# A change to a kernel

A Trainium2 kernel in Tile. Each change is traced through the code before it is run; then its result is given, and at the end why.

## The inputs

From the reference program:

~~~python
D_MODEL = 2048
BATCH = 1
SEQ = 256
DEPTH = 1
CHUNK = 64
PLE_DIM = 256
D_CONV = D_MODEL
CONV_WIDTH = 3
RET_HEADS = 8
RET_DK = D_MODEL // RET_HEADS
RET_DV = 2 * RET_DK
RET_QK = RET_HEADS * RET_DK
RET_V = RET_HEADS * RET_DV
D_FF = -(-8 * D_MODEL // (3 * 256)) * 256
ROPE_BASE = 10000.0
EPS = 1e-6
SPLITS = (D_CONV, D_CONV, D_CONV, RET_QK, RET_QK, RET_V, RET_V, D_MODEL, D_MODEL)
N_IN = sum(SPLITS)
kernel_name = "hybrid_shortconv_retention_block"
_first_inputs = setup_inputs
_narrow_inputs = setup_inputs
_drawn_inputs = setup_inputs
def setup_inputs(seed: int = 0) -> dict:
    key = jax.random.key(seed)
    ks = jax.random.split(key, 18)
    f32 = jnp.float32
    def w(k, shape, fan_in):
        return jax.random.normal(k, shape, f32) * (fan_in ** -0.5)
    def gain(k, shape):
        return 1.0 + 0.01 * jax.random.normal(k, shape, f32)
    return {
        "x": jax.random.normal(ks[0], (BATCH, SEQ, D_MODEL), f32),
        "p": jax.random.normal(ks[1], (DEPTH, BATCH, SEQ, PLE_DIM), f32),
        "g_mix": gain(ks[2], (DEPTH, D_MODEL)),
        "w_in": w(ks[3], (DEPTH, D_MODEL, N_IN), D_MODEL),
        "conv_w": w(ks[4], (DEPTH, CONV_WIDTH, D_CONV), CONV_WIDTH),
        "w_conv_out": w(ks[5], (DEPTH, D_CONV, D_MODEL), D_CONV),
        "g_ret": gain(ks[6], (DEPTH, RET_V)),
        "w_ret_out": w(ks[7], (DEPTH, RET_V, D_MODEL), RET_V),
        "w_o": w(ks[8], (DEPTH, D_MODEL, D_MODEL), D_MODEL),
        "g_ffn": gain(ks[9], (DEPTH, D_MODEL)),
        "w_ffn_in": w(ks[10], (DEPTH, D_MODEL, 2 * D_FF), D_MODEL),
        "w_ffn_out": w(ks[11], (DEPTH, D_FF, D_MODEL), D_FF),
        "g_ple": gain(ks[12], (DEPTH, D_MODEL)),
        "w_ple_gate": w(ks[13], (DEPTH, D_MODEL, D_MODEL), D_MODEL),
        "w_ple_proj": w(ks[14], (DEPTH, PLE_DIM, D_MODEL), PLE_DIM),
        "g_final": gain(ks[15], (D_MODEL,)),
    }
def setup_inputs(seed=0):
    import zlib
    import numpy as np
    out = dict(_first_inputs(seed))
    spreads = {}
    factors = {}
    for name, (base, spread) in spreads.items():
        noise = np.random.default_rng([zlib.crc32(name.encode()), seed]).standard_normal(out[name].shape)
        drawn = base * np.exp(spread * noise) if base else spread * noise
        out[name] = __import__('jax').numpy.asarray(drawn.astype(out[name].dtype))
    for name, factor in factors.items():
        out[name] = (out[name] * factor).astype(out[name].dtype)
    return out
def setup_inputs(seed=0):
    out = dict(_narrow_inputs(seed))
    wider = {'g_mix': 6.05, 'g_ret': 12.0, 'g_ffn': 10.32, 'g_ple': 12.0, 'g_final': 6.19}
    for name, times in wider.items():
        mean = out[name].mean()
        out[name] = (mean + times * (out[name] - mean)).astype(out[name].dtype)
    return out
def setup_inputs(seed=0):
    import zlib
    import numpy as np
    out = dict(_drawn_inputs(seed))
    spreads = {}
    factors = {'g_ple': 3.283}
    for name, (base, spread) in spreads.items():
        noise = np.random.default_rng([zlib.crc32(name.encode()), seed]).standard_normal(out[name].shape)
        drawn = base * np.exp(spread * noise) if base else spread * noise
        out[name] = __import__('jax').numpy.asarray(drawn.astype(out[name].dtype))
    for name, factor in factors.items():
        out[name] = (out[name] * factor).astype(out[name].dtype)
    return out
~~~

## The kernel

This version passes the check below. Parts that the changes do not touch are left out, as marked.

~~~python
from contextlib import ExitStack
from functools import partial
import numpy as np
import concourse.bass as bass
import concourse.tile as tile
from concourse import mybir
from concourse._compat import with_exitstack
from concourse.masks import make_identity
F32 = mybir.dt.float32
F32R = mybir.dt.float32r
AF = mybir.ActivationFunctionType
ALU = mybir.AluOpType
P = 128
D = 2048
S = 256
NT = S // P
PLE = 256
HEADS = 8
DK = 256
DV = 512
CHUNK = 64
D_FF = 5632
EPS = 1e-6
ROPE_BASE = 10000.0
W = 512
KG = 4
NBLK = 30
FAST3 = (False, True, False, True, False, True, False, False)
FAST2 = (False, True, False, True, False, False, False, False)
FAST4 = (False, True, False, True, True, False, True, False)
C_B, C_C, C_V = 0, D, 2 * D
C_Q, C_K = 3 * D, 4 * D
C_RV = 5 * D
C_RG = C_RV + HEADS * DV
C_GC = C_RG + HEADS * DV
C_GR = C_GC + D
G_MIX, G_FFN, G_PLE, G_CONV, G_RET = 0, 16, 32, 48, 96
def shape_constants():
    f32 = np.float32
    half = DK // 2
    inv = np.power(f32(ROPE_BASE), -np.arange(half, dtype=f32) / f32(half)).astype(f32)
    ang = np.arange(S, dtype=f32)[:, None] * inv[None, :]
    rope = np.stack([np.cos(ang), np.sin(ang)], axis=1).astype(f32)
    gamma = 1.0 - 2.0 ** (-5.0 - np.arange(HEADS))
    n, m = np.arange(S)[None, :], np.arange(S)[:, None]
    decay = np.power(gamma[:, None, None], np.abs(n - m)[None].astype(np.float64))
    decay = decay * (m // CHUNK <= n // CHUNK)[None] * DK**-0.5
    masks = np.concatenate([decay[:, :P, :P], decay[:, :P, :]], axis=2).astype(f32)
    return np.ascontiguousarray(rope), np.ascontiguousarray(masks)
# ... lines 50 to 72 left out
):
    nc = tc.nc
    PSUM = bass.MemoryType.PSUM
    const = ctx.enter_context(tc.tile_pool(name="const", bufs=1))
    small = ctx.enter_context(tc.tile_pool(name="small", bufs=2))
    blk_pool = ctx.enter_context(tc.tile_pool(name="blk", bufs=NBLK))
    diff_pool = ctx.enter_context(tc.tile_pool(name="diff", bufs=4))
    raw_pool = ctx.enter_context(tc.tile_pool(name="raw", bufs=3))
    part_pool = ctx.enter_context(tc.tile_pool(name="part", bufs=6))
    ps_pool = ctx.enter_context(tc.tile_pool(name="ps", bufs=8, space=PSUM))
    dram_pool = ctx.enter_context(tc.tile_pool(name="dram", bufs=1, space=bass.MemoryType.DRAM))
    x_v = x[0].rearrange("(t p) n -> p t n", p=P)
    out_v = out[0].rearrange("(t p) n -> p t n", p=P)
    def blk(shape, dtype, name):
        return blk_pool.tile(shape, dtype, tag="blk", name=name)
    def aux(name):
        return ps_pool.tile([P, 2, S], F32, tag="ps", name=name)
    def bank(name):
        return ps_pool.tile([P, W], F32, tag="ps", name=name)
    waiting = []
    def later(groups, fn):
        waiting.append([groups, fn])
    def group_done():
        for item in waiting:
            item[0] -= 1
        while waiting and min(item[0] for item in waiting) <= 0:
            i = next(i for i, item in enumerate(waiting) if item[0] <= 0)
            waiting.pop(i)[1]()
    gains = const.tile([P, P], F32, name="gains")
    gains_in = small.tile([P, P], F32, name="gains_in", bufs=1)
    mix_in = small.tile([G_FFN, P], F32, name="mix_in", bufs=1)
    nc.sync.dma_start(out=mix_in, in_=g_mix[0].rearrange("(c p) -> c p", p=P))
    ident = const.tile([P, P], F32, name="ident")
    make_identity(nc, ident)
    minus_half = const.tile([P, NT], F32, name="minus_half")
    nc.vector.memset(minus_half, -0.5)
    warm = small.tile([P, NT], F32, name="warm", bufs=1)
    nc.scalar.activation(out=warm, in_=minus_half, func=AF.Sigmoid)
    warm_ps = aux("warm_ps")
    for i in range(16):
        nc.tensor.transpose(out=warm_ps[:, 0, :P], in_=ident, identity=ident)
    def transposed(src, j0, name):
        pt = aux(name)
        for t in range(NT):
            for j in range(2):
                nc.tensor.transpose(
                    out=pt[:, j, t * P : (t + 1) * P],
                    in_=src[:, t, (j0 + j) * P : (j0 + j + 1) * P],
                    identity=ident,
                )
        return pt
    def transposed_split(src, name, gain=None, wide=W, forms=None, tiles=None):
        nk = wide // P
        hi = blk([P, nk, S], F32R, f"{name}_hi")
        lo = blk([P, nk, S], F32R, f"{name}_lo")
        for j0 in range(0, nk, 2):
            pt = transposed(src, j0, f"{name}_t{j0}")
            a = form_source(f"{name}_{j0}") if forms is not None and any(forms[1][len(forms[0]) :]) else None
            if gain is None:
                nc.scalar.copy(out=hi[:, j0 : j0 + 2, :], in_=pt)
                nc.vector.tensor_tensor(
                    out=lo[:, j0 : j0 + 2, :], in0=pt, in1=hi[:, j0 : j0 + 2, :].bitcast(F32), op=ALU.subtract
                )
            else:
                for j in range(2):
                    g = gains[:, gain + j0 + j : gain + j0 + j + 1]
                    nc.scalar.activation(out=hi[:, j0 + j, :], in_=pt[:, j, :], func=AF.Copy, scale=g)
                    nc.vector.scalar_tensor_tensor(
                        out=lo[:, j0 + j, :],
                        in0=pt[:, j, :],
                        scalar=g,
                        in1=hi[:, j0 + j, :].bitcast(F32),
                        op0=ALU.mult,
                        op1=ALU.subtract,
                    )
                    if a is not None:
                        nc.scalar.activation(out=a[:, j, :], in_=pt[:, j, :], func=AF.Copy, scale=g)
            if forms is not None:
                further_forms(a, *forms, f"{name}_{j0}")
        turned = [(hi[:, j, :], lo[:, j, :]) for j in range(nk)]
        if tiles is not None:
            tiles.append((hi, lo))
        return turned
    t1, t2 = slice(0, P), slice(P, 2 * P)
    def further_forms(a, forms, fast, name):
        i = len(forms)
        if not any(fast[i:]):
            forms.append(None)
            return
        stt = nc.vector.scalar_tensor_tensor
        tt = nc.vector.tensor_tensor
        n = 4 if fast[i] else 2
        mix = small.tile([P, 4, P], F32, tag="form_m", name=f"{name}_m", bufs=1)[:, :n, :]
        if fast[i]:
            a11, a12, a21, a22 = a[:, 0, t1], a[:, 1, t1], a[:, 0, t2], a[:, 1, t2]
            stt(out=mix[:, 0, :], in0=a21, scalar=-1.0, in1=a22, op0=ALU.mult, op1=ALU.subtract)
            stt(out=mix[:, 1, :], in0=mix[:, 0, :], scalar=-1.0, in1=a11, op0=ALU.mult, op1=ALU.subtract)
            tt(out=mix[:, 2, :], in0=a11, in1=a21, op=ALU.subtract)
            tt(out=mix[:, 3, :], in0=a12, in1=mix[:, 1, :], op=ALU.subtract)
            more = blk([P, 2, 4, P], F32R, f"{name}_s")
        else:
            tt(out=mix, in0=a[:, :, t1], in1=a[:, :, t2], op=ALU.subtract)
            more = diff_pool.tile([P, 2, 2, P], F32R, tag="diff", name=f"{name}_d")
        nc.scalar.copy(out=more[:, 0], in_=mix)
        tt(out=more[:, 1], in0=mix, in1=more[:, 0].bitcast(F32), op=ALU.subtract)
        forms.append([(more[:, 0, k, :], more[:, 1, k, :]) for k in range(n)])
    def form_source(name):
        return small.tile([P, 2, S], F32, tag="form_a", name=f"{name}_a", bufs=1)
    def thrice(ps, stat, mov, first, last):
        (xh, xl), (wh, wl) = stat, mov
        nc.tensor.matmul(out=ps, lhsT=xh, rhs=wh, start=first, stop=False)
        nc.tensor.matmul(out=ps, lhsT=xh, rhs=wl, start=False, stop=False)
        nc.tensor.matmul(out=ps, lhsT=xl, rhs=wh, start=False, stop=last)
    def plain_group(lhs, w, k0, c1, c2, name):
        ps = [[bank(f"{name}_ps{c}{t}") for t in range(NT)] for c in range(2)]
        n = D // P
        for k in range(0, n, 2):
            ws = halves(load_pair(w, k0 + k, c1, c2, f"{name}_{k}"), f"{name}_{k}")
            for j in range(2):
                xh, xl = lhs[k0 + k + j]
                for c in range(2):
                    for t, ts in enumerate((t1, t2)):
                        thrice(ps[c][t], (xh[:, ts], xl[:, ts]), ws[2 * c + j], k == j == 0, k + j == n - 1)
            group_done()
        return ps
    def product_group(lhs, forms, fast, w, c1, c2, name):
        last_fast = max(i for i, f in enumerate(fast) if f)
        left = {p: 0 for p in range(1, 9)}
        for i, f in enumerate(fast):
            for p in (1, 2, 3, 4, 5, 6, 7) if f else (2, 4, 3, 5) if i < last_fast else (2, 4, 3, 8):
                left[p] += 1 if f else 2
        total, banks = dict(left), {}
        def add(p, stat, mov):
            if p not in banks:
                banks[p] = bank(f"{name}_p{p}")
            thrice(banks[p], stat, mov, left[p] == total[p], left[p] == 1)
            left[p] -= 1
        tt = nc.vector.tensor_tensor
        ca = blk([P, NT, W], F32, f"{name}_ca")
        cb = blk([P, NT, W], F32, f"{name}_cb")
        for i, f in enumerate(fast):
            rows = w[2 * i * P : 2 * (i + 1) * P, :].rearrange("(c p) n -> p c n", p=P)
            raw = raw_pool.tile([P, 4, W], F32, tag="raw", name=f"{name}_raw{i}")
            nc.sync.dma_start(out=raw[:, 1:3, :], in_=rows[:, :, c1 : c1 + W])
            nc.sync.dma_start(out=raw[:, 0:4:3, :], in_=rows[:, :, c2 : c2 + W])
            blocks = lhs[2 * i : 2 * i + 2]
            (a11, a21), (a12, a22) = ([(h[:, t], l[:, t]) for t in (t1, t2)] for h, l in blocks)
            if f:
                b11, b21, b22 = halves(raw[:, 1:4, :], f"{name}_b{i}")
                hi, lo = (part_pool.tile([P, 4, W], F32R, tag="part", name=f"{name}_t{i}_{x}") for x in ("hi", "lo"))
                tt(out=raw[:, 1, :], in0=raw[:, 1, :], in1=raw[:, 0, :], op=ALU.subtract)
                tt(out=raw[:, 0, :], in0=raw[:, 3, :], in1=raw[:, 0, :], op=ALU.subtract)
                nc.scalar.copy(out=hi[:, 0:2, :], in_=raw[:, 0:2, :])
                tt(out=raw[:, 3, :], in0=raw[:, 3, :], in1=raw[:, 1, :], op=ALU.add)
                tt(out=raw[:, 2, :], in0=raw[:, 2, :], in1=raw[:, 3, :], op=ALU.subtract)
                nc.scalar.copy(out=hi[:, 2:4, :], in_=raw[:, 2:4, :])
                for js in (slice(0, 2), slice(2, 4)):
                    tt(out=lo[:, js, :], in0=raw[:, js, :], in1=hi[:, js, :].bitcast(F32), op=ALU.subtract)
                t3, tt1, t4, tt2 = ((hi[:, j, :], lo[:, j, :]) for j in range(4))
                s1, s2, s3, s4 = forms[i]
                for p, stat, mov in (
                    (1, a11, b11),
# ... lines 235 to 240 left out
                ):
                    add(p, stat, mov)
            else:
                b12, b11, b21, b22 = halves(raw, f"{name}_b{i}")
                for j, (x1, x2, b1, b2) in enumerate(((a11, a21, b11, b12), (a12, a22, b21, b22))):
                    add(2, x1, b1)
                    add(4, x2, b1)
                    if i < last_fast:
                        add(5, x2, b2)
                        add(3, forms[i][j], b2)
                    else:
                        add(3, x1, b2)
                        add(8, x2, b2)
            if i == last_fast:
                nc.scalar.copy(out=ca[:, 0, :], in_=banks[1])
                tt(out=cb[:, 0, :], in0=banks[6], in1=ca[:, 0, :], op=ALU.add)
                tt(out=ca[:, 1, :], in0=banks[7], in1=cb[:, 0, :], op=ALU.add)
                tt(out=cb[:, 1, :], in0=banks[5], in1=ca[:, 1, :], op=ALU.add)
                tt(out=cb[:, 0, :], in0=banks[5], in1=cb[:, 0, :], op=ALU.add)
            if i < len(fast) - 1:
                group_done()
        for p, c, t in ((2, ca, 0), (4, ca, 1), (3, cb, 0), (8, cb, 1)):
            if p in banks:
                tt(out=c[:, t, :], in0=banks[p], in1=c[:, t, :], op=ALU.add)
        group_done()
        return ca, cb
    def load(pieces, k0, kn, name, step=KG):
        raw = raw_pool.tile([P, KG, W], F32, tag="raw", name=f"{name}_raw")
        for j in range(0, kn, step):
            at, jn = 0, min(step, kn - j)
            for w, c0, cn in pieces:
                nc.sync.dma_start(
                    out=raw[:, j : j + jn, at : at + cn],
                    in_=w[(k0 + j) * P : (k0 + j + jn) * P, c0 : c0 + cn].rearrange("(c p) n -> p c n", p=P),
                )
                at += cn
        return raw
    def load_pair(w, k, c1, c2, name):
        raw = raw_pool.tile([P, 4, W], F32, tag="raw", name=f"{name}_raw")
        rows = w[k * P : (k + 2) * P, :].rearrange("(c p) n -> p c n", p=P)
        nc.sync.dma_start(out=raw[:, 0:2, :], in_=rows[:, :, c1 : c1 + W])
        nc.sync.dma_start(out=raw[:, 2:4, :], in_=rows[:, :, c2 : c2 + W])
        return raw
    last_copy = [None]
    def halves(src, name):
        n = src.shape[1]
        hi, lo = (part_pool.tile([P, 4, W], F32R, tag="part", name=f"{name}_{x}") for x in ("hi", "lo"))
        last_copy[0] = nc.scalar.copy(out=hi[:, :n, :], in_=src)
        nc.vector.tensor_tensor(out=lo[:, :n, :], in0=src, in1=hi[:, :n, :].bitcast(F32), op=ALU.subtract)
        return [(hi[:, j, :], lo[:, j, :]) for j in range(n)]
    def split(raw, kn, name, pool=None):
        if pool is None:
            return halves(raw[:, :kn, :], name)
        parts = []
        for h0 in range(0, kn, 2):
            hi, lo = (pool.tile([P, 2, W], F32R, tag="blk", name=f"{name}_{x}{h0}") for x in ("hi", "lo"))
            last_copy[0] = nc.scalar.copy(out=hi, in_=raw[:, h0 : h0 + 2, :])
            nc.vector.tensor_tensor(out=lo, in0=raw[:, h0 : h0 + 2, :], in1=hi.bitcast(F32), op=ALU.subtract)
            parts += [(hi[:, j, :], lo[:, j, :]) for j in range(2)]
        return parts
    def products(ps, left, right, t, first, last):
        (xh, xl), (wh, wl) = left, right
        ts = slice(t * P, (t + 1) * P)
        nc.tensor.matmul(out=ps, lhsT=xh[:, ts], rhs=wh, start=first, stop=False)
        nc.tensor.matmul(out=ps, lhsT=xh[:, ts], rhs=wl, start=False, stop=False)
        nc.tensor.matmul(out=ps, lhsT=xl[:, ts], rhs=wh, start=False, stop=last)
    def project(lhs, nk, pieces, name, loaded=None, before=None):
        ps = [bank(f"{name}_ps{t}") for t in range(NT)]
        for k0 in range(0, nk, KG):
            if before is not None:
                before(k0)
            kn = min(KG, nk - k0)
            if loaded is None:
                parts = split(load(pieces, k0, kn, name), kn, name)
            else:
                parts = sum((halves(raw, name) for raw in loaded[k0 // KG]), [])
            for j in range(kn):
                for t in range(NT):
                    products(ps[t], lhs[k0 + j], parts[j], t, k0 + j == 0, k0 + j == nk - 1)
            group_done()
        return ps
    def rsqrt(r, var, scale, name, bias=EPS):
        n = r.shape[1]
        v, h, y, e = (
            small.tile([P, NT], F32, tag=f"{name}_{x}", name=f"{name}_{x}")[:, :n] for x in ("v", "h", "y", "e")
# ... lines 326 to 335 left out
    class RowScale:
        def __init__(self, name, chunks=D // W):
            self.name = name
            self.parts = const.tile([P, NT, chunks], F32, name=f"{name}_parts")
            self.r = const.tile([P, NT], F32, name=f"{name}_r")
        def add(self, src, n, tiles=range(NT)):
            for t in tiles:
                junk = small.tile([P, W], F32, tag="junk", name="junk", bufs=1)
                nc.scalar.activation(
                    out=junk[:, : src.shape[2]],
                    in_=src[:, t, :],
                    func=AF.Square,
                    accum_out=self.parts[:, t, n : n + 1],
                )
        def done(self):
            s = small.tile([P, NT], F32, tag="ssum", name="ssum")
            nc.vector.reduce_sum(s, self.parts, axis=mybir.AxisListType.X)
            rsqrt(self.r, s, 1.0 / D, "rms")
            return [self.r[:, t : t + 1] for t in range(NT)]
        def so_far(self, t, n):
            s = small.tile([P, 1], F32, tag="part", name="part")
            nc.vector.reduce_sum(s, self.parts[:, t, :n], axis=mybir.AxisListType.X)
            nc.vector.tensor_scalar(out=s, in0=s, scalar1=1.0 / D, scalar2=EPS, op0=ALU.mult, op1=ALU.add)
            return s
        def done_with(self, t, n, s):
            rsqrt(self.r[:, t : t + 1], self.parts[:, t, n : n + 1], 1.0 / D, "rms", bias=s)
            return self.r[:, t : t + 1]
    hT, hT_tiles = [], []
    rows1 = RowScale("r1")
    x_in, loaded = [], []
    for n in range(D // W):
        t = blk([P, NT, W], F32, f"x_in{n}")
        step = W // 2 if n == 0 else W
        for c in range(n * W, (n + 1) * W, step):
            nc.sync.dma_start(out=t[:, :, c - n * W : c - n * W + step], in_=x_v[:, :, c : c + step])
        x_in.append(t)
        loaded.append([])
        for k in range(n * KG, (n + 1) * KG, 2):
            raw = blk([P, 2, W], F32, f"g0_raw{k}")
            rows = w_in[0][k * P : (k + 2) * P, C_RG : C_RG + W]
            nc.sync.dma_start(out=raw, in_=rows.rearrange("(c p) n -> p c n", p=P))
            loaded[n].append(raw)
    mix_ps = aux("mix_ps")
    nc.tensor.transpose(out=mix_ps[:, 0, :G_FFN], in_=mix_in, identity=ident[:G_FFN, :G_FFN])
    nc.vector.tensor_copy(gains[:, :G_FFN], mix_ps[:, 0, :G_FFN])
    def ready_x(k0):
        n = k0 // KG
        hT.extend(transposed_split(x_in[n], f"hT{n}", G_MIX + 4 * n, tiles=hT_tiles))
    first = project(hT, D // P, [], "g0", loaded=loaded, before=ready_x)
    with tc.issue_after(last_copy[0].ins):
        for n in range(D // W):
            rows1.add(x_in[n], n)
    r1 = rows1.done()
    for row, src in (
        (G_FFN, g_ffn),
        (G_PLE, g_ple),
        (G_CONV, conv_w.rearrange("a t d -> a (t d)")),
        (G_RET, g_ret),
    ):
        n = src.shape[1] // P
        nc.sync.dma_start(out=gains_in[row : row + n, :], in_=src[0].rearrange("(c p) -> c p", p=P))
    nc.vector.memset(gains_in[:G_FFN, :], 0.0)
    rope_sb = const.tile([P, NT, 2, DK // 2], F32, name="rope_sb")
    nc.sync.dma_start(out=rope_sb, in_=rope.rearrange("(t p) a f -> p t a f", p=P))
    def ready_gains():
        gains_ps = aux("gains_ps")
        nc.tensor.transpose(out=gains_ps[:, 0, :P], in_=gains_in, identity=ident)
        nc.vector.tensor_copy(gains[:, G_FFN:], gains_ps[:, 0, G_FFN:P])
    later(3, ready_gains)
    yrT = []
    def scores(h, qkT, mask):
        sc = aux(f"sc{h}")
        for i, m in enumerate((1, 0)):
            ms = slice(m * P, (m + 1) * P)
            for d in range(2):
                (qh, ql), (kh, kl) = qkT[d], qkT[2 + d]
                for n, (kk, qq) in enumerate(((kh, qh), (kh, ql), (kl, qh))):
                    nc.tensor.matmul(
                        out=sc[:, i, :], lhsT=kk[:, ms], rhs=qq, start=d == n == 0, stop=d == 1 and n == 2
                    )
        pr = small.tile([P, 3 * P], F32, tag="pr", name=f"pr{h}", bufs=1)
        ph = small.tile([P, 3 * P], F32R, tag="ph", name=f"ph{h}", bufs=1)
        pl = small.tile([P, 3 * P], F32R, tag="pl", name=f"pl{h}", bufs=1)
        nc.vector.tensor_tensor(
            out=pr, in0=sc.rearrange("p a n -> p (a n)")[:, P:], in1=mask, op=ALU.mult
        )
        nc.scalar.copy(out=ph, in_=pr)
        nc.vector.tensor_tensor(out=pl, in0=pr, in1=ph.bitcast(F32), op=ALU.subtract)
        return ph, pl
    def mix_values(h, ph, pl, vh, vl, on):
        o_ps = []
        stats = small.tile([P, NT, 2], F32, tag="stats", name=f"stats{h}")
        for t, blocks in enumerate((((1, 0),), ((2, 0), (0, 1)))):
# ... lines 429 to 439 left out
            bn = small.tile([P, 6], F32, tag="bn", name="bn")
# ... lines 441 to 443 left out
        rstd = small.tile([P, NT], F32, tag="rstd", name=f"rstd{h}")
        rsqrt(rstd, stats[:, :, 1], 1.0, "gn")
        shift = small.tile([P, NT], F32, tag="shift", name=f"shift{h}")
# ... lines 447 to 453 left out
    def turn_qk(h, qk, qkT):
        qkT.extend(transposed_split(qk, f"qkT{h}"))
    def attend(h, qkT, mask, vh, vl, on, sg):
        ph, pl = scores(h, qkT, mask)
        later(1, partial(mix, h, ph, pl, vh, vl, on, sg))
    def mix(h, ph, pl, vh, vl, on, sg):
        mix_values(h, ph, pl, vh, vl, on)
        if sg is not None:
            gated(h, on, sg)
    def gated(h, on, sg):
        nc.vector.tensor_tensor(out=on, in0=on, in1=sg, op=ALU.mult)
        later(1, partial(turn_y, h, on))
    def turn_y(h, on):
        yrT.extend(transposed_split(on, f"yrT{h}", G_RET + 4 * h))
    def gate(h, ps=None):
        if ps is None:
            ps = project(hT, D // P, [(w_in[0], C_RG + h * DV, DV)], f"g{h}")
        sg = blk([P, NT, W], F32, f"sg{h}")
        for t in range(NT):
            nc.scalar.activation(out=sg[:, t, :], in_=ps[t], func=AF.Sigmoid, scale=r1[t])
            nc.vector.scalar_tensor_tensor(
                out=sg[:, t, :], in0=ps[t], scalar=r1[t], in1=sg[:, t, :], op0=ALU.mult, op1=ALU.mult
            )
        return sg
    hF = []
    def make_hF():
        for n in range(D // W):
            hi, lo = hT_tiles[n]
            for j0 in (0, 2):
                a = form_source(f"hF{n}_{j0}")
                if any(FAST3[len(hF) :]):
                    js = slice(j0, j0 + 2)
                    nc.vector.tensor_tensor(
                        out=a, in0=hi[:, js, :].bitcast(F32), in1=lo[:, js, :].bitcast(F32), op=ALU.add
                    )
                further_forms(a, hF, FAST3, f"hF{n}_{j0}")
    def rope(h, ps):
        qk = blk([P, NT, W], F32, f"qk{h}")
        for t in range(NT):
            ab = blk([P, 2, 4, P], F32, f"ab{h}_{t}")
            for which in range(2):
                nc.vector.scalar_tensor_tensor(
                    out=ab[:, which],
                    in0=ps[t].rearrange("p (g f) -> p g f", f=P),
                    scalar=r1[t],
                    in1=rope_sb[:, t, which, :].unsqueeze(1).broadcast_to([P, 4, P]),
                    op0=ALU.mult,
                    op1=ALU.mult,
                )
            o4 = qk[:, t, :].rearrange("p (g e f) -> p g e f", e=2, f=P)
            a4 = ab[:, 0].rearrange("p (g e) f -> p g e f", e=2)
            b4 = ab[:, 1].rearrange("p (g e) f -> p g e f", e=2)
            nc.vector.tensor_tensor(
                out=o4[:, :, 0, :], in0=a4[:, :, 0, :], in1=b4[:, :, 1, :], op=ALU.subtract
            )
            nc.vector.tensor_tensor(out=o4[:, :, 1, :], in0=a4[:, :, 1, :], in1=b4[:, :, 0, :], op=ALU.add)
        return qk
    def attend_early(h, qkT, mask, probs):
        probs.extend(scores(h, qkT, mask))
    def mix_late(h, probs, vh, vl, on, sg):
        mix(h, *probs, vh, vl, on, sg)
    def head(h):
        mask = small.tile([P, 3 * P], F32, tag="mask", name=f"mask{h}")
        nc.sync.dma_start(out=mask, in_=masks[h])
        ps = project(hT, D // P, [(w_in[0], C_Q + h * DK, DK), (w_in[0], C_K + h * DK, DK)], f"qk{h}")
        qkT, probs = [], []
        later(2, partial(turn_qk, h, rope(h, ps), qkT))
        later(5, partial(attend_early, h, qkT, mask, probs))
        g, v = product_group(hT, hF, FAST2, w_in[0], C_RG + h * DV, C_RV + h * DV, f"gv{h}")
        sig = blk([P, NT, W], F32, f"sig{h}")
        vh = blk([P, NT, W], F32R, f"vh{h}")
        vl = blk([P, NT, W], F32R, f"vl{h}")
        for t in range(NT):
            nc.scalar.activation(out=vh[:, t, :], in_=v[:, t, :], func=AF.Copy, scale=r1[t])
            nc.vector.scalar_tensor_tensor(
                out=vl[:, t, :],
                in0=v[:, t, :],
                scalar=r1[t],
                in1=vh[:, t, :].bitcast(F32),
                op0=ALU.mult,
                op1=ALU.subtract,
            )
        for t in range(NT):
            nc.scalar.activation(out=sig[:, t, :], in_=g[:, t, :], func=AF.Sigmoid, scale=r1[t])
            nc.vector.scalar_tensor_tensor(
                out=g[:, t, :], in0=g[:, t, :], scalar=r1[t], in1=sig[:, t, :], op0=ALU.mult, op1=ALU.mult
            )
        on = blk([P, NT, W], F32, f"on{h}")
        later(1, partial(mix_late, h, probs, vh, vl, on, g))
    def first_head(h, ps):
        mask = small.tile([P, 3 * P], F32, tag="mask", name=f"mask{h}")
        nc.sync.dma_start(out=mask, in_=masks[h])
        sg = gate(h, ps)
        later(2, make_hF)
        ps = project(hT, D // P, [(w_in[0], C_Q + h * DK, DK), (w_in[0], C_K + h * DK, DK)], f"qk{h}")
        qk = rope(h, ps)
        qkT = []
        later(2, partial(turn_qk, h, qk, qkT))
        ps = project(hT, D // P, [(w_in[0], C_RV + h * DV, DV)], f"v{h}")
        vh = blk([P, NT, W], F32R, f"vh{h}")
        vl = blk([P, NT, W], F32R, f"vl{h}")
        for t in range(NT):
            nc.scalar.activation(out=vh[:, t, :], in_=ps[t], func=AF.Copy, scale=r1[t])
            nc.vector.scalar_tensor_tensor(
                out=vl[:, t, :],
                in0=ps[t],
                scalar=r1[t],
                in1=vh[:, t, :].bitcast(F32),
                op0=ALU.mult,
                op1=ALU.subtract,
            )
        on = blk([P, NT, W], F32, f"on{h}")
        later(1, partial(attend, h, qkT, mask, vh, vl, on, sg))
    acc = [dram_pool.tile([P, NT, W], F32, name=f"acc{n}") for n in range(D // W)]
    def ret_out(half):
        n0 = half * D // P
        for n in range(0, D // W, 2):
            ps = plain_group(yrT, w_ret_out[0], n0, n * W, (n + 1) * W, f"ro{half}_{n}")
            for c in (n, n + 1):
                part = blk([P, NT, W], F32, f"acc{half}_{c}")
                if half == 1:
                    nc.sync.dma_start(out=part, in_=acc[c])
                for t in range(NT):
                    if half == 0:
                        nc.scalar.copy(out=part[:, t, :], in_=ps[c - n][t])
                    else:
                        nc.vector.tensor_tensor(out=part[:, t, :], in0=ps[c - n][t], in1=part[:, t, :], op=ALU.add)
                nc.sync.dma_start(out=acc[c], in_=part)
    first_head(0, first)
    for h in range(1, HEADS // 2):
        head(h)
    head(4)
    ret_out(0)
    for h in range(5, HEADS):
        head(h)
    ycT = []
    def conv_u(n, u, uT, y):
        nc.vector.memset(uT[:, :, 0:2], 0.0)
        for j0 in (0, 2):
            pt = transposed(u, j0, f"uT{n}_{j0}")
            nc.scalar.copy(out=uT[:, j0 : j0 + 2, 2:], in_=pt)
        for j in range(4):
            c = G_CONV + 4 * n + j
            nc.scalar.activation(out=y[:, j, :], in_=uT[:, j, 0:S], func=AF.Copy, scale=gains[:, c : c + 1])
            for tap in (1, 2):
                c += 16
                nc.vector.scalar_tensor_tensor(
                    out=y[:, j, :],
                    in0=uT[:, j, tap : tap + S],
                    scalar=gains[:, c : c + 1],
                    in1=y[:, j, :],
                    op0=ALU.mult,
                    op1=ALU.add,
                )
    def conv_gate(n, cb, y):
        yh = blk([P, 4, S], F32R, f"ych{n}")
        yl = blk([P, 4, S], F32R, f"ycl{n}")
        for j0 in (0, 2):
            js = slice(j0, j0 + 2)
            pt = transposed(cb, j0, f"bT{n}_{j0}")
            nc.vector.tensor_tensor(out=y[:, js, :], in0=pt, in1=y[:, js, :], op=ALU.mult)
            nc.scalar.copy(out=yh[:, js, :], in_=y[:, js, :])
            nc.vector.tensor_tensor(
                out=yl[:, js, :], in0=y[:, js, :], in1=yh[:, js, :].bitcast(F32), op=ALU.subtract
            )
        ycT.extend((yh[:, j, :], yl[:, j, :]) for j in range(4))
    ys = {}
    def conv_cv(n):
        c, v = product_group(hT, hF, FAST2, w_in[0], C_C + n * W, C_V + n * W, f"cv{n}")
        for t in range(NT):
            nc.scalar.activation(out=c[:, t, :], in_=c[:, t, :], func=AF.Copy, scale=r1[t])
            nc.vector.scalar_tensor_tensor(
                out=v[:, t, :], in0=v[:, t, :], scalar=r1[t], in1=c[:, t, :], op0=ALU.mult, op1=ALU.mult
            )
        uT = small.tile([P, 4, S + 2], F32, tag="uT", name=f"uT{n}", bufs=1)
        ys[n] = blk([P, 4, S], F32, f"y{n}")
        later(2, partial(conv_u, n, v, uT, ys[n]))
    def conv_b(n):
        bs = product_group(hT, hF, FAST2, w_in[0], C_B + n * W, C_B + (n + 1) * W, f"cb{n}")
        for i, b in enumerate(bs):
            for t in range(NT):
                nc.scalar.activation(out=b[:, t, :], in_=b[:, t, :], func=AF.Copy, scale=r1[t])
            later(2 + i, partial(conv_gate, n + i, b, ys[n + i]))
    ps = plain_group(hT, w_in[0], 0, C_B, C_B + W, "cb0")
    first_b = [blk([P, NT, W], F32, f"cb0_{i}") for i in range(2)]
    for i, b in enumerate(first_b):
        for t in range(NT):
            nc.scalar.activation(out=b[:, t, :], in_=ps[i][t], func=AF.Copy, scale=r1[t])
# ... lines 642 to 649 left out
    def turn_m(n, m):
        mT.extend(transposed_split(m, f"mT{n}"))
    for n in range(D // W):
        gc, gr = product_group(hT, hF, FAST3, w_in[0], C_GC + n * W, C_GR + n * W, f"gate{n}")
        for g in (gc, gr):
            for t in range(NT):
                nc.scalar.activation(out=g[:, t, :], in_=g[:, t, :], func=AF.Sigmoid, scale=r1[t])
        ret = blk([P, NT, W], F32, f"ret{n}")
        nc.sync.dma_start(out=ret, in_=acc[n])
        nc.vector.tensor_tensor(out=gr, in0=gr, in1=ret, op=ALU.mult)
        gates.append((gc, gr))
    for n in range(0, D // W, 2):
        ps = plain_group(ycT, w_conv_out[0], 0, n * W, (n + 1) * W, f"co{n}")
# ... lines 663 to 668 left out
    x1, h2T, h2F = [], [], []
    rows2 = RowScale("r2")
    def turn_x(n, xn, rows, gain, turned, name, forms=None):
        turned.extend(transposed_split(xn, f"{name}{n}", gain + 4 * n, forms=forms))
        rows.add(xn, n)
    for n in range(0, D // W, 2):
        ps = plain_group(mT, w_o[0], 0, n * W, (n + 1) * W, f"wo{n}")
        for i in range(2):
            xn = blk([P, NT, W], F32, f"x1_{n + i}")
            nc.sync.dma_start(out=xn, in_=x_v[:, :, (n + i) * W : (n + i + 1) * W])
            for t in range(NT):
                nc.vector.tensor_tensor(out=xn[:, t, :], in0=ps[i][t], in1=xn[:, t, :], op=ALU.add)
            x1.append(xn)
            later(1 + i, partial(turn_x, n + i, xn, rows2, G_FFN, h2T, "h2T", (h2F, FAST4)))
    aT = {}
    x2, h3T, pT = x1, [], []
    rows3 = RowScale("r3")
    NF = D_FF // W
    scale2 = [None]
    def turn_a(n, a):
        aT[n] = transposed_split(a, f"aT{n}")
    def ffn_in(n):
        a, b = product_group(h2T, h2F, FAST4 if n > 1 else FAST2, w_ffn_in[0], n * W, D_FF + n * W, f"f{n}")
        r2 = scale2[0] = scale2[0] or rows2.done()
        sa = blk([P, NT, W], F32, f"sa{n}")
        for t in range(NT):
            nc.scalar.activation(out=sa[:, t, :], in_=a[:, t, :], func=AF.Sigmoid, scale=r2[t])
            nc.vector.scalar_tensor_tensor(
                out=a[:, t, :], in0=a[:, t, :], scalar=r2[t], in1=sa[:, t, :], op0=ALU.mult, op1=ALU.mult
            )
            nc.vector.scalar_tensor_tensor(
                out=a[:, t, :], in0=b[:, t, :], scalar=r2[t], in1=a[:, t, :], op0=ALU.mult, op1=ALU.mult
            )
        later(2, partial(turn_a, n, a))
    def ffn_out(chunks, c, last=False):
        ps = [bank(f"fo{chunks[0]}_{c}_ps{t}") for t in range(NT)]
        for n in chunks:
            raw = load([(w_ffn_out[0], c * W, W)], n * KG, KG, f"fo{n}_{c}")
            ws = split(raw, KG, f"fo{n}_{c}")
            for j in range(KG):
                for t in range(NT):
                    ends = n == chunks[0] and j == 0, n == chunks[-1] and j == KG - 1
                    products(ps[t], aT[n][j], ws[j], t, *ends)
            group_done()
        for t in range(NT):
            nc.vector.tensor_tensor(out=x1[c][:, t, :], in0=ps[t], in1=x1[c][:, t, :], op=ALU.add)
        if last:
            later(1, partial(turn_x, c, x2[c], rows3, G_PLE, h3T, "h3T"))
    def turn_p(p_in):
        pT.extend(transposed_split(p_in, "pT", wide=PLE))
# ... lines 719 to 730 left out
    rows4 = RowScale("r4", D // W + 1)
    def embed(t, n, pg, pp, y, part):
        nc.scalar.activation(out=y[:, t, :], in_=pg, func=AF.Sigmoid, scale=r3[t])
        nc.vector.tensor_tensor(out=y[:, t, :], in0=pp, in1=y[:, t, :], op=ALU.mult)
        nc.vector.tensor_tensor(out=y[:, t, :], in0=y[:, t, :], in1=part[:, t, :], op=ALU.add)
        rows4.add(y, n, [t])
# ... lines 737 to 752 left out
    parts = []
    for k0 in range(0, D // P, KG):
        raw = load([(w_ple_gate[0], last * W, W)], k0, KG, f"pg{last}_{k0}")
        parts += split(raw, KG, f"pg{last}_{k0}", pool=blk_pool)
    y = blk([P, NT, W], F32, f"x3_{last}")
    halves = [slice(0, W // 2), slice(W // 2, W)]
    for t in range(NT):
        for i, half in enumerate(halves):
# ... lines 761 to 778 left out
_INS = [
# ... lines 780 to 782 left out
def kernel(**inputs):
# ... lines 784 to 789 left out
    for name, value in given:
        a = np.ascontiguousarray(value)
        arrays[f"in_{name}_dram"] = a
        args.append(
            nc.dram_tensor(f"in_{name}_dram", a.shape, mybir.dt.from_np(a.dtype), kind="ExternalInput").ap()
        )
    args.append(nc.dram_tensor("out_0_dram", (1, S, D), F32, kind="ExternalOutput").ap())
# ... lines 797 to 801 left out
~~~

## The check

Each version is built for the chip and then run in the instruction-level simulator with its race detector on. The run must end, and the outputs must be finite and agree with the reference within bounds. A version can fail by a data race, a semaphore race, a deadlock, NaN or inf, wrong values, a read of memory that it has not written, or a refusal by the build. The simulator fills memory that was never written with NaN and refuses most reads of bytes that still belong to an earlier tile. Tile gives a tile its slot at its first write; tiles of one tag take their slots in the order in which the code first writes them, while other ready work may be reordered; a deadlock over slots is found when the kernel is built.

## Change 1, to the kernel above

~~~diff
--- before.py
+++ after.py
@@ -24,10 +24,8 @@
 ROPE_BASE = 10000.0
 W = 512
 KG = 4
-NBLK = 30
-FAST3 = (False, True, False, True, False, True, False, False)
-FAST2 = (False, True, False, True, False, False, False, False)
-FAST4 = (False, True, False, True, True, False, True, False)
+NBLK = 29
+FORMS_RET, FORMS_MIX, FORMS_FFN = "----DSDS", "DSDSDS--", "SDSDSDS-"
 C_B, C_C, C_V = 0, D, 2 * D
 C_Q, C_K = 3 * D, 4 * D
 C_RV = 5 * D
@@ -76,7 +74,7 @@
     const = ctx.enter_context(tc.tile_pool(name="const", bufs=1))
     small = ctx.enter_context(tc.tile_pool(name="small", bufs=2))
     blk_pool = ctx.enter_context(tc.tile_pool(name="blk", bufs=NBLK))
-    diff_pool = ctx.enter_context(tc.tile_pool(name="diff", bufs=4))
+    diff_pool = ctx.enter_context(tc.tile_pool(name="diff", bufs=6))
     raw_pool = ctx.enter_context(tc.tile_pool(name="raw", bufs=3))
     part_pool = ctx.enter_context(tc.tile_pool(name="part", bufs=6))
     ps_pool = ctx.enter_context(tc.tile_pool(name="ps", bufs=8, space=PSUM))
@@ -127,7 +125,7 @@
         lo = blk([P, nk, S], F32R, f"{name}_lo")
         for j0 in range(0, nk, 2):
             pt = transposed(src, j0, f"{name}_t{j0}")
-            a = form_source(f"{name}_{j0}") if forms is not None and any(forms[1][len(forms[0]) :]) else None
+            a = form_source(f"{name}_{j0}") if forms is not None and forms[1][len(forms[0])] != "-" else None
             if gain is None:
                 nc.scalar.copy(out=hi[:, j0 : j0 + 2, :], in_=pt)
                 nc.vector.tensor_tensor(
@@ -154,16 +152,16 @@
             tiles.append((hi, lo))
         return turned
     t1, t2 = slice(0, P), slice(P, 2 * P)
-    def further_forms(a, forms, fast, name):
-        i = len(forms)
-        if not any(fast[i:]):
+    def further_forms(a, forms, kinds, name):
+        kind = kinds[len(forms)]
+        if kind == "-":
             forms.append(None)
             return
         stt = nc.vector.scalar_tensor_tensor
         tt = nc.vector.tensor_tensor
-        n = 4 if fast[i] else 2
+        n = 4 if kind == "S" else 2
         mix = small.tile([P, 4, P], F32, tag="form_m", name=f"{name}_m", bufs=1)[:, :n, :]
-        if fast[i]:
+        if kind == "S":
             a11, a12, a21, a22 = a[:, 0, t1], a[:, 1, t1], a[:, 0, t2], a[:, 1, t2]
             stt(out=mix[:, 0, :], in0=a21, scalar=-1.0, in1=a22, op0=ALU.mult, op1=ALU.subtract)
             stt(out=mix[:, 1, :], in0=mix[:, 0, :], scalar=-1.0, in1=a11, op0=ALU.mult, op1=ALU.subtract)
@@ -195,11 +193,12 @@
                         thrice(ps[c][t], (xh[:, ts], xl[:, ts]), ws[2 * c + j], k == j == 0, k + j == n - 1)
             group_done()
         return ps
-    def product_group(lhs, forms, fast, w, c1, c2, name):
-        last_fast = max(i for i, f in enumerate(fast) if f)
+    def product_group(lhs, forms, fast, w, c1, c2, name, k0=0, order=range(8)):
+        last_fast = max(at for at, i in enumerate(order) if i in fast)
         left = {p: 0 for p in range(1, 9)}
-        for i, f in enumerate(fast):
-            for p in (1, 2, 3, 4, 5, 6, 7) if f else (2, 4, 3, 5) if i < last_fast else (2, 4, 3, 8):
+        for at, i in enumerate(order):
+            f = i in fast
+            for p in (1, 2, 3, 4, 5, 6, 7) if f else (2, 4, 3, 5) if at < last_fast else (2, 4, 3, 8):
                 left[p] += 1 if f else 2
         total, banks = dict(left), {}
         def add(p, stat, mov):
@@ -210,18 +209,20 @@
         tt = nc.vector.tensor_tensor
         ca = blk([P, NT, W], F32, f"{name}_ca")
         cb = blk([P, NT, W], F32, f"{name}_cb")
-        for i, f in enumerate(fast):
-            rows = w[2 * i * P : 2 * (i + 1) * P, :].rearrange("(c p) n -> p c n", p=P)
+        for at, i in enumerate(order):
+            f = i in fast
+            k = k0 + 2 * i
+            rows = w[k * P : (k + 2) * P, :].rearrange("(c p) n -> p c n", p=P)
             raw = raw_pool.tile([P, 4, W], F32, tag="raw", name=f"{name}_raw{i}")
             nc.sync.dma_start(out=raw[:, 1:3, :], in_=rows[:, :, c1 : c1 + W])
             nc.sync.dma_start(out=raw[:, 0:4:3, :], in_=rows[:, :, c2 : c2 + W])
-            blocks = lhs[2 * i : 2 * i + 2]
+            blocks = lhs[k : k + 2]
             (a11, a21), (a12, a22) = ([(h[:, t], l[:, t]) for t in (t1, t2)] for h, l in blocks)
             if f:
                 b11, b21, b22 = halves(raw[:, 1:4, :], f"{name}_b{i}")
                 hi, lo = (part_pool.tile([P, 4, W], F32R, tag="part", name=f"{name}_t{i}_{x}") for x in ("hi", "lo"))
-                tt(out=raw[:, 1, :], in0=raw[:, 1, :], in1=raw[:, 0, :], op=ALU.subtract)
-                tt(out=raw[:, 0, :], in0=raw[:, 3, :], in1=raw[:, 0, :], op=ALU.subtract)
+                b12 = raw[:, 0:1, :].broadcast_to([P, 2, W])
+                tt(out=raw[:, 1::-1, :], in0=raw[:, 1:4:2, :], in1=b12, op=ALU.subtract)
                 nc.scalar.copy(out=hi[:, 0:2, :], in_=raw[:, 0:2, :])
                 tt(out=raw[:, 3, :], in0=raw[:, 3, :], in1=raw[:, 1, :], op=ALU.add)
                 tt(out=raw[:, 2, :], in0=raw[:, 2, :], in1=raw[:, 3, :], op=ALU.subtract)
@@ -245,19 +246,19 @@
                 for j, (x1, x2, b1, b2) in enumerate(((a11, a21, b11, b12), (a12, a22, b21, b22))):
                     add(2, x1, b1)
                     add(4, x2, b1)
-                    if i < last_fast:
+                    if at < last_fast:
                         add(5, x2, b2)
                         add(3, forms[i][j], b2)
                     else:
                         add(3, x1, b2)
                         add(8, x2, b2)
-            if i == last_fast:
+            if at == last_fast:
                 nc.scalar.copy(out=ca[:, 0, :], in_=banks[1])
                 tt(out=cb[:, 0, :], in0=banks[6], in1=ca[:, 0, :], op=ALU.add)
                 tt(out=ca[:, 1, :], in0=banks[7], in1=cb[:, 0, :], op=ALU.add)
                 tt(out=cb[:, 1, :], in0=banks[5], in1=ca[:, 1, :], op=ALU.add)
                 tt(out=cb[:, 0, :], in0=banks[5], in1=cb[:, 0, :], op=ALU.add)
-            if i < len(fast) - 1:
+            if at < len(order) - 1:
                 group_done()
         for p, c, t in ((2, ca, 0), (4, ca, 1), (3, cb, 0), (8, cb, 1)):
             if p in banks:
@@ -402,7 +403,7 @@
         nc.tensor.transpose(out=gains_ps[:, 0, :P], in_=gains_in, identity=ident)
         nc.vector.tensor_copy(gains[:, G_FFN:], gains_ps[:, 0, G_FFN:P])
     later(3, ready_gains)
-    yrT = []
+    yrT, yrF = [], ([], [])
     def scores(h, qkT, mask):
         sc = aux(f"sc{h}")
         for i, m in enumerate((1, 0)):
@@ -464,7 +465,7 @@
         nc.vector.tensor_tensor(out=on, in0=on, in1=sg, op=ALU.mult)
         later(1, partial(turn_y, h, on))
     def turn_y(h, on):
-        yrT.extend(transposed_split(on, f"yrT{h}", G_RET + 4 * h))
+        yrT.extend(transposed_split(on, f"yrT{h}", G_RET + 4 * h, forms=(yrF[h // 4], FORMS_RET)))
     def gate(h, ps=None):
         if ps is None:
             ps = project(hT, D // P, [(w_in[0], C_RG + h * DV, DV)], f"g{h}")
@@ -481,12 +482,12 @@
             hi, lo = hT_tiles[n]
             for j0 in (0, 2):
                 a = form_source(f"hF{n}_{j0}")
-                if any(FAST3[len(hF) :]):
+                if FORMS_MIX[len(hF)] != "-":
                     js = slice(j0, j0 + 2)
                     nc.vector.tensor_tensor(
                         out=a, in0=hi[:, js, :].bitcast(F32), in1=lo[:, js, :].bitcast(F32), op=ALU.add
                     )
-                further_forms(a, hF, FAST3, f"hF{n}_{j0}")
+                further_forms(a, hF, FORMS_MIX, f"hF{n}_{j0}")
     def rope(h, ps):
         qk = blk([P, NT, W], F32, f"qk{h}")
         for t in range(NT):
@@ -512,14 +513,16 @@
         probs.extend(scores(h, qkT, mask))
     def mix_late(h, probs, vh, vl, on, sg):
         mix(h, *probs, vh, vl, on, sg)
-    def head(h):
+    def head(h, between=None):
         mask = small.tile([P, 3 * P], F32, tag="mask", name=f"mask{h}")
         nc.sync.dma_start(out=mask, in_=masks[h])
         ps = project(hT, D // P, [(w_in[0], C_Q + h * DK, DK), (w_in[0], C_K + h * DK, DK)], f"qk{h}")
         qkT, probs = [], []
         later(2, partial(turn_qk, h, rope(h, ps), qkT))
         later(5, partial(attend_early, h, qkT, mask, probs))
-        g, v = product_group(hT, hF, FAST2, w_in[0], C_RG + h * DV, C_RV + h * DV, f"gv{h}")
+        if between is not None:
+            between()
+        g, v = product_group(hT, hF, (1, 3, 5), w_in[0], C_RG + h * DV, C_RV + h * DV, f"gv{h}")
         sig = blk([P, NT, W], F32, f"sig{h}")
         vh = blk([P, NT, W], F32R, f"vh{h}")
         vl = blk([P, NT, W], F32R, f"vl{h}")
@@ -568,24 +571,21 @@
     def ret_out(half):
         n0 = half * D // P
         for n in range(0, D // W, 2):
-            ps = plain_group(yrT, w_ret_out[0], n0, n * W, (n + 1) * W, f"ro{half}_{n}")
-            for c in (n, n + 1):
-                part = blk([P, NT, W], F32, f"acc{half}_{c}")
+            order = (4, 5, 6, 7, 0, 1, 2, 3)
+            name = f"ro{half}_{n}"
+            rs = product_group(yrT, yrF[half], (5, 7), w_ret_out[0], n * W, (n + 1) * W, name, n0, order)
+            for c, r in zip((n, n + 1), rs):
                 if half == 1:
+                    part = blk([P, NT, W], F32, f"part{c}")
                     nc.sync.dma_start(out=part, in_=acc[c])
-                for t in range(NT):
-                    if half == 0:
-                        nc.scalar.copy(out=part[:, t, :], in_=ps[c - n][t])
-                    else:
-                        nc.vector.tensor_tensor(out=part[:, t, :], in0=ps[c - n][t], in1=part[:, t, :], op=ALU.add)
-                nc.sync.dma_start(out=acc[c], in_=part)
+                    nc.vector.tensor_tensor(out=r, in0=r, in1=part, op=ALU.add)
+                nc.sync.dma_start(out=acc[c], in_=r)
     first_head(0, first)
     for h in range(1, HEADS // 2):
         head(h)
     head(4)
-    ret_out(0)
     for h in range(5, HEADS):
-        head(h)
+        head(h, partial(ret_out, 0) if h == 5 else None)
     ycT = []
     def conv_u(n, u, uT, y):
         nc.vector.memset(uT[:, :, 0:2], 0.0)
@@ -619,7 +619,7 @@
         ycT.extend((yh[:, j, :], yl[:, j, :]) for j in range(4))
     ys = {}
     def conv_cv(n):
-        c, v = product_group(hT, hF, FAST2, w_in[0], C_C + n * W, C_V + n * W, f"cv{n}")
+        c, v = product_group(hT, hF, (1, 3), w_in[0], C_C + n * W, C_V + n * W, f"cv{n}")
         for t in range(NT):
             nc.scalar.activation(out=c[:, t, :], in_=c[:, t, :], func=AF.Copy, scale=r1[t])
             nc.vector.scalar_tensor_tensor(
@@ -629,7 +629,7 @@
         ys[n] = blk([P, 4, S], F32, f"y{n}")
         later(2, partial(conv_u, n, v, uT, ys[n]))
     def conv_b(n):
-        bs = product_group(hT, hF, FAST2, w_in[0], C_B + n * W, C_B + (n + 1) * W, f"cb{n}")
+        bs = product_group(hT, hF, (1, 3), w_in[0], C_B + n * W, C_B + (n + 1) * W, f"cb{n}")
         for i, b in enumerate(bs):
             for t in range(NT):
                 nc.scalar.activation(out=b[:, t, :], in_=b[:, t, :], func=AF.Copy, scale=r1[t])
@@ -650,7 +650,7 @@
     def turn_m(n, m):
         mT.extend(transposed_split(m, f"mT{n}"))
     for n in range(D // W):
-        gc, gr = product_group(hT, hF, FAST3, w_in[0], C_GC + n * W, C_GR + n * W, f"gate{n}")
+        gc, gr = product_group(hT, hF, (1, 3, 5), w_in[0], C_GC + n * W, C_GR + n * W, f"gate{n}")
         for g in (gc, gr):
             for t in range(NT):
                 nc.scalar.activation(out=g[:, t, :], in_=g[:, t, :], func=AF.Sigmoid, scale=r1[t])
@@ -679,7 +679,7 @@
             for t in range(NT):
                 nc.vector.tensor_tensor(out=xn[:, t, :], in0=ps[i][t], in1=xn[:, t, :], op=ALU.add)
             x1.append(xn)
-            later(1 + i, partial(turn_x, n + i, xn, rows2, G_FFN, h2T, "h2T", (h2F, FAST4)))
+            later(1 + i, partial(turn_x, n + i, xn, rows2, G_FFN, h2T, "h2T", (h2F, FORMS_FFN)))
     aT = {}
     x2, h3T, pT = x1, [], []
     rows3 = RowScale("r3")
@@ -688,7 +688,7 @@
     def turn_a(n, a):
         aT[n] = transposed_split(a, f"aT{n}")
     def ffn_in(n):
-        a, b = product_group(h2T, h2F, FAST4 if n > 1 else FAST2, w_ffn_in[0], n * W, D_FF + n * W, f"f{n}")
+        a, b = product_group(h2T, h2F, (0, 2, 4, 6) if n > 1 else (0, 2), w_ffn_in[0], n * W, D_FF + n * W, f"f{n}")
         r2 = scale2[0] = scale2[0] or rows2.done()
         sa = blk([P, NT, W], F32, f"sa{n}")
         for t in range(NT):
@@ -699,7 +699,7 @@
             nc.vector.scalar_tensor_tensor(
                 out=a[:, t, :], in0=b[:, t, :], scalar=r2[t], in1=a[:, t, :], op0=ALU.mult, op1=ALU.mult
             )
-        later(2, partial(turn_a, n, a))
+        later(3 if n < NF - 1 else 2, partial(turn_a, n, a))
     def ffn_out(chunks, c, last=False):
         ps = [bank(f"fo{chunks[0]}_{c}_ps{t}") for t in range(NT)]
         for n in chunks:
~~~

### Trace

**Step 1. The hunks in order.**
- Constants: `NBLK` goes from 30 to 29; boolean tuples become kind strings.
- `diff_pool`: `bufs` goes from 4 to 6.
- `transposed_split`, `further_forms`: chosen by one character ("S", "D", "-").
- `product_group`: `fast` is a set of indices, with new `k0`, `order` and position `at`.
- Two subtractions on `raw` become one with a reversed output and a broadcast operand.
- `turn_y` makes forms for `yrT` in `yrF[h // 4]`.
- `make_hF`: new test.
- `head(h, between)`; `gv` uses (1, 3, 5).
- `ret_out` uses `product_group`, and half 0 moves inside head 5.
- conv, gate and ffn calls: index sets.
- `turn_a`: delay 3, or 2 for the last chunk.

**Step 2. Space.** A blk slot is 2·512·4 = 4096 bytes per partition; a diff slot is 2·2·128·4 = 2048. Before: 30·4096 + 4·2048 = 131072. After: 29·4096 + 6·2048 = 131072. No tag is added in `small` or `const`. The byte total is unchanged, so space closes.

**Step 3. Does every block have the form it reads?** Before the last fast position a plain pair reads `forms[i][j]`; a fast pair unpacks four.
- `FORMS_MIX` "DSDSDS--": (1, 3, 5) needs D at 0, 2, 4; (1, 3) needs D at 0, 2. Both present.
- `FORMS_FFN` "SDSDSDS-": (0, 2, 4, 6) needs D at 1, 3, 5; (0, 2) needs D at 1. Present.
- `FORMS_RET` "----DSDS" with order (4,5,6,7,0,1,2,3) and (5, 7): `last_fast` = 3. Position 0 is i=4, D; 1 is i=5, S; 2 is i=6, D; 3 is i=7, S. Positions 4 to 7 are i=0..3 and take products 3 and 8, so the `None` entries are not touched.

The index `kinds[len(forms)]` reaches 7 at most: four calls of two pairs fill each list, and heads 0–3 and 4–7 have separate lists.

**Step 4. Start and stop flags.** The counting loop and the running loop use the same `at < last_fast`, and `add` takes the start from `left[p] == total[p]`. In `ret_out`, bank 5 is counted 2+1+2+1 = 6; plain blocks give two `add(5...)` each before position 3, fast ones one. Product 8 gets 4·2. The Trainium skill's PSUM page says a first matmul with the clear flag must open a group; each bank is its own tile, so one group's clear does not touch another's. The seven-row list is partly left out, but it is not altered.

**Step 5. The merged subtraction.** Slots are 0 = b12, 1 = b11, 2 = b21, 3 = b22. `out=raw[:, 1::-1, :]` walks slots 1, 0; `raw[:, 1:4:2, :]` walks 1, 3; `b12` walks 0, 0. So slot 1 = b11 − b12, then slot 0 = b22 − b12, as before. Is b12 overwritten before its first use? Plane 0 reads all of slot 0 and writes slot 1; plane 1 reads each element of slot 0 at the position it writes. The Trainium skill's Vector page gives fp32 `tensor_tensor` the 1× mode only, one element stream, so the split halves of the two-port mode do not arise. All operands start at partition 0 in SBUF, so the quadrant rule is met. Shapes are all [P, 2, W]. Whether the builder's slicing accepts `1::-1` is not shown by any printed line; that stays a residual risk, since an access pattern is a list of step and count and a step of −W is expressible.

**Step 6. Indices of `ret_out`.** `k = k0 + 2 * i`: half 0 covers chunks 0..15, half 1 covers 16..31; `w_ret_out` has 4096/128 = 32 chunks. At the call in head 5, has `yrT` its 16 entries? `turn_y` of head 3 ran in head 4's projection, so yes. For half 1, `turn_y` of head 7 needs two group ends; `plain_group` "cb0" supplies eight. The call of `ret_out(1)` lies in the left-out lines.

**Step 7. Slots of blk around head 5.** Residents are hT 8 and hF S-forms 3, giving 11. At head 5: yrT of heads 0–3 is 8 and yrF[0] S-forms 2, giving 21. The projection runs `mix_late` of head 4 (vh, vl, g, on: 25), then `turn_y` of head 4 (two more; after it on, vh, vl, g go): 23. `rope` takes qk and two ab tiles: 26, then 24. In `ret_out`, `turn_qk` at the second group end adds 2 (26), and qk goes (25). ca and cb, written at position 3, make 27. `attend_early` at the fifth group end frees two: 25. The second group's ca and cb need 27, fewer if the first pair's store has landed. All fit 29, and every release hangs on earlier code.

**Step 8. Later slot peaks.** Gates: 11 + ycT 8 + gc/gr 8 + `ret` 1 = 28. This fits 29. In the FFN: x1 4, h2T 8, four S tiles, 16 as before. Between head 7 and the gates, yrT, yrF[1], conv tiles, ca, cb and `part` share slots; lines 642 to 649 set that order. With four tiles of finished conv output the printed pieces give 21 + 4 + 2 + 2 = 29, which still fits; the real order is unseen.

**Step 9. diff slots.** hF holds 3 until the gates end; yrF[0] holds 2 until half 0 ends; yrF[1] takes 2 in heads 6 and 7. Peak is 5 with reuse from the free pool, below 6. FFN takes 3 after the gates' last reads.

**Step 10. PSUM.** A group with a fast block open holds products 1 to 7, seven banks, and the eighth is left for `turn_qk` or `scores`. With (1, 3, 5), `attend_early` fires after position 4, still with seven open: 7 + 1 = 8. The two `transposed` tiles take that bank in turn, freed by Scalar and Vector reads that await no later matmul. Product 8 starts after banks 1, 5, 6 and 7 are drained. `mix` needs more banks but runs in a projection or `plain_group`.

**Step 11. `ph`, `pl` with one buffer.** Scores of head 5 are written in `ret_out`; head 4's were last read in the projection before. They wait until `mix_late` of head 5, registered after `gv`. No later `scores` is written between.

**Step 12. The delay of `turn_a`.** With delay 3, a batch's last chunk must be read at the fourth group end or later. A batch of four chunks fires `turn_a` after its third, just before `aT[n]` is indexed; the last chunk keeps 2, enough for a batch of three. The batches stand in lines 719 to 730, unseen.

**Step 13. DRAM order.** `acc[c]` is stored from `r`, loaded into `part` in half 1, and stored again; Tile orders these on the DRAM tile. `part` is filled whole before the add.

**Step 14. Weighing.** No printed line yields a fault. The riskiest new access is the in-place reversed subtraction, closed by plane order in `out=raw[:, 1::-1, :]` against `b12` from slot 0. Remaining doubt: negative-step slicing, unseen batches, and blk slots near the convolution. The forecast is a pass.

Verdict before the run: it passes the check (chance of passing: 75 in 100).

### Result

The version passed the check.

## Why change 1 passed

A near version deadlocked:

~~~text
DeadlockException: Deadlock detected!
Tile uT1_6582 (needed by I-6661, InstMemset from kernel.py::601) is waiting for a slot of tag 'uT' of pool 'small' (bufs=1); all of that tag's slots are held by uT0_6254.
Tile mask6_3997 (needed by I-3998, InstDMACopy from kernel.py::528) is waiting for a slot of tag 'mask' of pool 'small' (bufs=2); all of that tag's slots are held by mask4_2366, mask5_2910.
Tile yrT3_0_d_2482 (needed by I-2483, InstTensorCopy from kernel.py::175) is waiting for a slot of tag 'diff' of pool 'diff' (bufs=4); all of that tag's slots are held by hF0_0_d_483, hF1_0_d_500, hF2_0_d_517, yrT2_0_d_1938.
[cut]
~~~

From that version to this one (the hunks that bear on the fault; 4 others are left out):

~~~diff
--- before.py
+++ after.py
@@ -25,6 +25,6 @@
 W = 512
 KG = 4
-NBLK = 30
-FORMS_MIX, FORMS_FFN, FORMS_RET = "DSDSDS--", "SDSDSDS-", "----DSDS"
+NBLK = 29
+FORMS_RET, FORMS_MIX, FORMS_FFN = "----DSDS", "DSDSDS--", "SDSDSDS-"
 C_B, C_C, C_V = 0, D, 2 * D
 C_Q, C_K = 3 * D, 4 * D
@@ -75,5 +75,5 @@
     small = ctx.enter_context(tc.tile_pool(name="small", bufs=2))
     blk_pool = ctx.enter_context(tc.tile_pool(name="blk", bufs=NBLK))
-    diff_pool = ctx.enter_context(tc.tile_pool(name="diff", bufs=4))
+    diff_pool = ctx.enter_context(tc.tile_pool(name="diff", bufs=6))
     raw_pool = ctx.enter_context(tc.tile_pool(name="raw", bufs=3))
     part_pool = ctx.enter_context(tc.tile_pool(name="part", bufs=6))
~~~

The near version failed at the `diff` pool, which `bufs=6` keeps right here. The rule comes from the message: a tile waits while all slots of its tag are held.

`FORMS_MIX` "DSDSDS--" writes three D tiles. They stay live until the gates, whose `product_group(hT, hF, (1, 3, 5), ...)` reads forms 0, 2 and 4. `FORMS_RET` "----DSDS" adds two per half: pair 4 (head 2) and pair 6 (head 3). Both must be live together: `ret_out(0)` runs two groups over the same `yrF[0]`, so pair 4's tile is read again in the second group, after the first has read pair 6's. The need is 3 + 2 = 5.

The near version had the same three strings with `bufs=4`. Its message names exactly these: `yrT3_0_d` waits while `hF0_0_d`, `hF1_0_d`, `hF2_0_d` and `yrT2_0_d` hold all four. The `uT` and `mask` waits are likely consequences, since those tiles belong to heads and convolutions later in the code.

Six slots cover five. The 4096 bytes for the two extra slots come from `NBLK` 30 to 29, leaving 131072. Whether 30 blocks with six would fit was not run.

On a chip. No chip run of this version is shown, and a pass in the simulator leaves that open.

The trace in hindsight. The forecast was right. Step 9 decided it: 3 for `hF`, 2 for each half of `yrF`, peak 5 below 6, a need that the near version's four slots could not hold. It did not say why pair 4's tile outlives the write of pair 6's, and step 14 named the reversed subtraction as riskiest instead of this pool.

No step's conclusion is found false; the "at the fourth group end" of step 12 should read "in the fourth group", since `turn_a` fires at the third group end and the read follows it. Recounted: 131072 bytes in step 2, 6 for bank 5 in step 4, 27 blocks in step 7, 28 in step 8.

Steps 6, 8 and 12 leaned on left-out lines: the call of `ret_out(1)`, the convolution's order and the FFN batches. The result settles these for the checker, with the `1::-1` slice of step 5.

To carry over. When a change makes a second set of long-lived tiles under an existing tag, count the tiles of both sets that must be live together, up to the last group that reads them, against that tag's `bufs`.
